# A change to a kernel

A Trainium2 kernel in Tile for eight cores. Each change is traced through the code before it is run; then its result is given, and at the end why.

## The inputs

From the reference program:

~~~python
D_MODEL = 1024
BATCH = 1
SEQ = 1024
DEPTH = 1
MEM_LEN = 256
HG_HEADS = 4
HG_DK = 128
HG_DV = 128
HG_WIDTH = HG_HEADS * HG_DV
HG_CHUNK = 64
SG_GROUPS = 4
SG_DIM = 128
SG_WIDTH = SG_GROUPS * SG_DIM
SG_CHUNK = 128
MIX_WIDTH = HG_WIDTH + SG_WIDTH
IN_WIDTH = 4 * HG_WIDTH + 2 * SG_WIDTH
X_HEADS = 4
X_HEAD_DIM = D_MODEL // X_HEADS
D_FF = 2816
ALPHA = (2.0 * DEPTH) ** 0.25
BETA = (8.0 * DEPTH) ** -0.25
LN_EPS = 1e-5
kernel_name = "hybrid_hgrn2_sgu_macaron_deepnorm"
_drawn_inputs = setup_float32
def setup_float32(seed: int = 0) -> dict:
    key = jax.random.key(0)
    ks = iter(jax.random.split(key, 48))
    L = DEPTH
    def nrm(shape, scale):
        return jax.random.normal(next(ks), shape, jnp.float32) * scale
    def gain(shape):
        return 1.0 + nrm(shape, 0.05)
    def bias(shape):
        return nrm(shape, 0.01)
    d_in = D_MODEL ** -0.5
    f_in = D_FF ** -0.5
    return {
        "x": nrm((BATCH, SEQ, D_MODEL), 1.0),
        "mem": nrm((BATCH, MEM_LEN, D_MODEL), 1.0),
        "ffn1_w_gate": nrm((L, D_MODEL, D_FF), d_in),
        "ffn1_w_up": nrm((L, D_MODEL, D_FF), d_in),
        "ffn1_w_down": nrm((L, D_FF, D_MODEL), f_in * BETA),
        "ln1_g": gain((L, D_MODEL)),
        "ln1_b": bias((L, D_MODEL)),
        "w_in": nrm((L, D_MODEL, IN_WIDTH), d_in),
        "hg_lb_logits": nrm((DEPTH + 1, HG_HEADS, HG_DK), 0.5),
        "hg_norm_g": gain((L, HG_DV)),
        "sg_ln_g": gain((L, SG_GROUPS, SG_DIM)),
        "sg_ln_b": bias((L, SG_GROUPS, SG_DIM)),
        "sg_w_s": nrm((L, SG_GROUPS, SG_CHUNK, SG_CHUNK), SG_CHUNK ** -0.5),
        "sg_b_s": gain((L, SG_GROUPS, SG_CHUNK)),
        "w_out": nrm((L, MIX_WIDTH, D_MODEL), (MIX_WIDTH ** -0.5) * BETA),
        "ln2_g": gain((L, D_MODEL)),
        "ln2_b": bias((L, D_MODEL)),
        "mem_ln_g": gain((L, D_MODEL)),
        "mem_ln_b": bias((L, D_MODEL)),
        "xa_w_q": nrm((L, D_MODEL, D_MODEL), d_in),
        "xa_w_k": nrm((L, D_MODEL, D_MODEL), d_in),
        "xa_w_v": nrm((L, D_MODEL, D_MODEL), d_in * BETA),
        "xa_w_o": nrm((L, D_MODEL, D_MODEL), d_in * BETA),
        "ln3_g": gain((L, D_MODEL)),
        "ln3_b": bias((L, D_MODEL)),
        "ffn2_w_gate": nrm((L, D_MODEL, D_FF), d_in),
        "ffn2_w_up": nrm((L, D_MODEL, D_FF), d_in),
        "ffn2_w_down": nrm((L, D_FF, D_MODEL), f_in * BETA),
        "ln4_g": gain((L, D_MODEL)),
        "ln4_b": bias((L, D_MODEL)),
    }
def setup_float32(seed=0):
    import zlib
    import numpy as np
    out = dict(_drawn_inputs(seed))
    spreads = {}
    factors = {'ln1_b': 4.805,
     'hg_norm_g': 5.016,
     'sg_ln_g': 7.085,
     'sg_ln_b': 30.206,
     'sg_b_s': 5.238,
     'ln2_b': 5.637,
     'mem_ln_g': 8.0,
     'mem_ln_b': 41.0,
     'ln3_b': 5.657,
     'ln4_b': 5.86}
    for name, (base, spread) in spreads.items():
        noise = np.random.default_rng([zlib.crc32(name.encode()), seed]).standard_normal(out[name].shape)
        drawn = base * np.exp(spread * noise) if base else spread * noise
        out[name] = __import__('jax').numpy.asarray(drawn.astype(out[name].dtype))
    for name, factor in factors.items():
        out[name] = (out[name] * factor).astype(out[name].dtype)
    return out
def setup_inputs():
    return {k: jnp.asarray(v).astype(jnp.bfloat16) for k, v in setup_float32(0).items()}
~~~

## The kernel

This version passes the check below. Parts that the changes do not touch are left out, as marked.

~~~python
import numpy as np
from concourse import bass, mybir
from concourse.libnrt import PhysicalAddress, get_dma_mask_from_physical, logical_to_physical_core_id
F32 = mybir.dt.float32
BF16 = mybir.dt.bfloat16
U16 = mybir.dt.uint16
AF = mybir.ActivationFunctionType
OP = mybir.AluOpType
# ... lines 9 to 14 stand in the diff
EPS_R = EPS / (ALPHA * ALPHA)
BIG = 1e34
def input_shard_spec():
    tok2 = ("core_a", "core_b")
    all8 = ("core_a", "core_b", "hbm")
    return {
        "x": (None, tok2, None),
        "ffn1_w_gate": (None, None, "hbm"),
        "ffn1_w_up": (None, None, "hbm"),
        "ffn1_w_down": (None, "hbm", None),
        "xa_w_k": (None, None, all8),
        "xa_w_v": (None, None, all8),
    }
def kernel(tc, ins, outs):
    nc = tc.nc
    V, A, T, G, S = nc.vector, nc.scalar, nc.tensor, nc.gpsimd, nc.sync
    out = outs[0]
    before = np.zeros((8 * P, 8), np.float32)
    for c in range(8):
        before[c * P:(c + 1) * P, :c] = 1.0
    before_t = nc.inline_tensor(before)
    from contextlib import ExitStack
    with ExitStack() as st:
        cst = st.enter_context(tc.tile_pool(name="cst", bufs=1))
        wp = st.enter_context(tc.tile_pool(name="wp", bufs=10))
        act = st.enter_context(tc.tile_pool(name="act", bufs=1))
        rot = st.enter_context(tc.tile_pool(name="rot", bufs=2))
        pmm = st.enter_context(tc.tile_pool(name="pmm", bufs=4, space=bass.MemoryType.PSUM))
        py = st.enter_context(tc.tile_pool(name="py", bufs=1, space=bass.MemoryType.PSUM))
        ptr = st.enter_context(tc.tile_pool(name="ptr", bufs=2, space=bass.MemoryType.PSUM))
        def mm_bank(shape, dt=F32):
            return pmm.tile(shape, dt, tag="mm", name="mm")
        def tr_bank(shape):
# ... lines 48 to 53 stand in the diff
        kv_all = act.tile([P, 8, 512], BF16, name="kv_all")
        be_mine = act.tile([P, 4], F32, name="be_mine")
        be_all = act.tile([P, 8, 4], F32, name="be_all")
        st_mine = act.tile([P, 512], BF16, name="st_mine")
        st_all = act.tile([P, 8, 512], BF16, name="st_all")
        o_mine = act.tile([P, D], BF16, name="o_mine")
        o_all = act.tile([P, 2, 7, 512], BF16, name="o_all")
        cc = st.enter_context(tc.collective(
            replica_groups=[list(range(8))],
            shared_outs=[part_recv[:], kv_all[:], be_all[:], st_all[:], o_all[:]], sems=6))
        s_part, s_kv, s_be, s_st, s_o0, s_o1 = cc.sems
        region = [None]
        def order(*engines):
            if region[0] is not None:
                region[0].__exit__(None, None, None)
            region[0] = tc.manual_schedule(engines=set(engines)) if engines else None
            if engines:
                region[0].__enter__()
        PE, ACT, DVE, POOL = (mybir.EngineType.PE, mybir.EngineType.Activation, mybir.EngineType.DVE,
                              mybir.EngineType.Pool)
        order(PE)
        xin = [act.tile([P, D], BF16, tag="tmp", bufs=8, name="xin") for _ in range(2)]
        for b in range(2):
            S.dma_start(out=xin[b][:], in_=ins["x"][0, b * P:(b + 1) * P, :])
        pid_a = A.partition_id()
        pid_v = V.partition_id()
        issued, depth = [], [3]
        def load(out, in_):
            d = S.dma_start(out=out, in_=in_)
            if len(issued) >= depth[0]:
                tc.add_manual_dep(d.ins, issued[-depth[0]].ins.name, mybir.DependencyInfo(
                    mybir.DependencyClass.Sync, mybir.DependencyReason.DATA), reason="pace")
            issued.append(d)
        def wtile():
            return wp.tile([P, 4096], BF16, tag="w", name="w")
        wg, wu, wd = ins["ffn1_w_gate"], ins["ffn1_w_up"], ins["ffn1_w_down"]
        f1_gu = []
        for p in range(6):
            n = 256 if p < 5 else 128
# ... lines 93 to 100 stand in the diff
            tv = t[:].rearrange("p (b n) -> p b n", b=4)
            for b0 in range(0, nb, 2):
                b1 = min(b0 + 2, nb)
                load(out=tv[:, b0:b1, :],
                     in_=w[r0 + b0 * P:r0 + b1 * P, :].rearrange("(b p) n -> p b n", p=P))
            return tv
        def load_cols(w, c0, n):
            t = wtile()
            tv = t[:].rearrange("p (k n) -> p k n", k=KB)
            for k0 in (0, 4):
                load(out=tv[:, k0:k0 + 4, 0:n],
                     in_=w[k0 * P:(k0 + 4) * P, c0:c0 + n].rearrange("(k p) n -> p k n", p=P))
            return tv
        f1_d = [load_rows(wd[0], b * P, min(4, 11 - b)) for b in (0, 4, 8)]
        memt = act.tile([P, 2, D], BF16, tag="m6", name="memt")
        load(out=memt[:], in_=ins["mem"][0].rearrange("(b p) d -> p b d", p=P))
        wkv = wtile()
        wkvv = wkv[:].rearrange("p (four k n) -> p four k n", four=4, k=KB)
        for j, nm in enumerate(("xa_w_k", "xa_w_v")):
            load(out=wkvv[:, j], in_=ins[nm][0].rearrange("(k p) n -> p k n", p=P))
        sgw = act.tile([P, 4, P], BF16, name="sgw")
        load(out=sgw[:], in_=ins["sg_w_s"][0].rearrange("g t s -> t g s"))
# ... lines 123 to 129 left out
        w_g = load_cols(w_in, 1536, 512)
        w_o = [load_rows(ins["w_out"][0], b * 512, 4) for b in range(2)]
        w_xq = [load_cols(ins["xa_w_q"][0], b * 512, 512) for b in range(2)]
        w_xo = [load_rows(ins["xa_w_o"][0], b * 512, 4) for b in range(2)]
        ln4 = cst.tile([P, 2, D], BF16, name="ln4")
        load(out=ln4[:, 0, :], in_=ins["ln4_g"][0:1, :].to_broadcast([P, D]))
        load(out=ln4[:, 1, :], in_=ins["ln4_b"][0:1, :].to_broadcast([P, D]))
# ... lines 137 to 143 left out
        ident = cst.tile([P, P], BF16, name="ident")
        G.memset(ident[:], 0.0)
        G.affine_select(out=ident[:], in_=ident[:], compare_op=OP.not_equal, fill=1.0, base=0,
                        pattern=[[-1, P]], channel_multiplier=1)
        tri = cst.tile([P, P], BF16, name="tri")
        G.memset(tri[:], 1.0)
        G.affine_select(out=tri[:], in_=tri[:], compare_op=OP.is_ge, fill=0.0, base=0,
                        pattern=[[1, P]], channel_multiplier=-1)
        ones_col = cst.tile([P, 1], BF16, name="ones_col")
        G.memset(ones_col[:], 1.0)
        ones_row = cst.tile([1, P], F32, name="ones_row")
        G.memset(ones_row[:], 1.0)
        mhalf = cst.tile([P, 4], F32, name="mhalf")
        G.memset(mhalf[:], -0.5)
        segm = cst.tile([P, 4, P], F32, name="segm")
        G.memset(segm[:], 1.0)
        G.memset(segm[:, :, 0:1], 0.0)
        rows = cst.tile([P, P], BF16, name="rows")
        G.memset(rows[:], 0.0)
        names = [("ln1_g", 8), ("ln1_b", 8), ("ln2_g", 8), ("ln2_b", 8), ("ln3_g", 8), ("ln3_b", 8),
                 ("mem_ln_g", 8), ("mem_ln_b", 8), ("hg_lb_logits", 8), ("sg_ln_g", 4), ("hg_norm_g", 1)]
        col = {}
        r = 0
        for nm, n in names:
            ap = ins[nm]
            if nm == "hg_lb_logits":
                src = ap.rearrange("a h d -> (a h) d")
            elif nm == "sg_ln_g":
                src = ap[0]
            elif nm == "hg_norm_g":
                src = ap[0:1, :]
            else:
                src = ap[0].rearrange("(k p) -> k p", p=P)
            G.dma_start(out=rows[r:r + n, :], in_=src)
            col[nm] = r
            r += n
        sgrow = cst.tile([1, 2, 512], BF16, name="sgrow")
        G.dma_start(out=sgrow[:, 0, :], in_=ins["sg_ln_b"][0].rearrange("g c -> (g c)").unsqueeze(0))
        G.dma_start(out=sgrow[:, 1, :], in_=ins["sg_b_s"][0].rearrange("g c -> (g c)").unsqueeze(0))
        pid_g = G.partition_id()
        bef = cst.tile([P, 8], F32, name="bef")
        G.dma_start(out=bef[:], in_=before_t[bass.ds(pid_g * P, P), :])
# ... lines 186 to 191 stand in the diff
                for k in range(4):
                    T.transpose(tp[:, k, :], xin[b][:, (hf * 4 + k) * P:(hf * 4 + k + 1) * P], ident[:])
                if hf == 0:
# ... lines 195 to 200 stand in the diff
            gp = mm_bank([P, 2, 256])
            up = mm_bank([P, 2, 256])
            for dst, j in ((gp, 0), (up, 1)):
                for b in range(nb):
                    for k in range(KB):
                        T.matmul(dst[:, b, :], lhsT=f1_gu[p][:, j, k, b * P:(b + 1) * P], rhs=xT[:, k, :],
                                 start=(k == 0), stop=(k == KB - 1))
            sg = rot.tile([P, 2, 256], F32, tag="sg", name="sg")
            A.activation(out=sg[:, 0:nb], in_=gp[:, 0:nb], func=AF.Silu)
            V.scalar_tensor_tensor(out=hT[:, 2 * p:2 * p + nb, :], in0=sg[:, 0:nb], scalar=0.5 / ALPHA,
                                   in1=up[:, 0:nb], op0=OP.mult, op1=OP.mult)
        prm = cst.tile([P, P], F32, name="prm")
        tp = tr_bank([P, 4, P])
        T.transpose(tp[:, 0, :], rows[:], ident[:])
        V.tensor_copy(out=prm[:], in_=tp[:, 0, :])
        def pc(nm, i):
            return prm[:, col[nm] + i:col[nm] + i + 1]
        def ffn1_down(dst, hf, c0, first, last):
            for b in range(11):
                T.matmul(dst[:], lhsT=hT[:, b, c0:c0 + P], rhs=f1_d[b // 4][:, b % 4, hf * 512:hf * 512 + 512],
                         start=(first and b == 0), stop=(last and b == 10), skip_group_check=True)
        for hf in range(2):
            yp = mm_bank([P, 512])
            ffn1_down(yp, hf, 0, True, True)
            if hf == 0:
                A.copy(out=part_mine[:, 0:512], in_=yp[:])
            else:
                V.tensor_copy(out=part_mine[:, 512:1024], in_=yp[:])
        for arm in tc.SwitchCoreId([mybir.EngineType.Pool], n=128):
            me = arm.pa.phys
            pa = PhysicalAddress.from_phys(me ^ 1)
            cc.remote_dma(part_recv[:], part_mine[:], remote_sem=s_part, pid=pa.pnc, routing_id=pa.rid,
                          dma_engine_mask=get_dma_mask_from_physical(me, me ^ 1))
        cc.wait_inc(s_part, 16, acquire=[part_recv[:]])
        def residual(dst, hf, src, c0):
            for k in range(4):
                kk = hf * 4 + k
                T.matmul(dst[:, k * P:(k + 1) * P], lhsT=src[:, kk, c0:c0 + P], rhs=ident[:],
                         start=(k == 0), stop=False, skip_group_check=True)
        y = ybank()
        for hf in range(2):
            residual(y[hf], hf, xT, P)
            ffn1_down(y[hf], hf, P, False, False)
# ... lines 244 to 266 stand in the diff
                    T.transpose(tp[:, k, :], n[:, kk * P:(kk + 1) * P], ident[:])
                for k in range(4):
                    kk = hf * 4 + k
                    if hf == 0:
                        A.activation(out=dst[:, kk, c0:c0 + P], in_=tp[:, k, :], func=AF.Identity,
                                     scale=pc(gn, kk), bias=pc(bn, kk))
# ... lines 273 to 312 stand in the diff
        V.tensor_tensor(out=lb[:, 1, :], in0=prm[:, lo + 4:lo + 8], in1=prm[:, lo:lo + 4], op=OP.subtract)
        A.activation(out=lb[:, 2, :], in_=lb[:, 1, :], func=AF.Exp)
        V.tensor_scalar(out=lb[:, 2, :], in0=lb[:, 2, :], scalar1=1.0, scalar2=None, op0=OP.add)
        V.reciprocal(out=lb[:, 0, :], in_=lb[:, 2, :])
        V.tensor_scalar(out=lb[:, 1, :], in0=lb[:, 0, :], scalar1=-1.0, scalar2=1.0, op0=OP.mult, op1=OP.add)
# ... lines 318 to 326 stand in the diff
            return ps
        def out_part(y, hf, w, src, kks, last):
            for kk in kks:
                T.matmul(y[hf][:], lhsT=src[:, kk, :], rhs=w[kk // 4][:, kk % 4, hf * 512:hf * 512 + 512],
                         start=False, stop=(last and kk == kks[-1]), skip_group_check=True)
        def proj_tok(w, src):
            ps = mm_bank([P, 512])
            for k in range(KB):
                T.matmul(ps[:], lhsT=src[:, k, :], rhs=w[:, k, :], start=(k == 0), stop=(k == KB - 1))
            return ps
        order(PE, ACT, DVE, POOL)
        sig = act.tile([P, 4, P], F32, tag="tmp", bufs=8, name="sig")
        lf = act.tile([P, 4, P], F32, tag="tmp", bufs=8, name="lf")
        kk_ = act.tile([P, 4, P], F32, name="kk_")
        bcs = act.tile([P, 4, P], F32, name="bcs")
        kt = act.tile([P, 4, 4, P], BF16, tag="m6", name="kt")
        sc = act.tile([P, 4, P], BF16, name="sc")
        iv = act.tile([P, 512], BF16, name="iv")
        dke = act.tile([P, 4, P], F32, tag="tmp", bufs=8, name="dke")
        kdT = act.tile([P, 4, P], BF16, name="kdT")
        bm_ = act.tile([P, 4, 4, 32], F32, tag="tmp", bufs=8, name="bm_")
        es = [act.tile([P, 4, P], F32, tag="ke", bufs=4, name="ke") for _ in range(4)]
        eb = act.tile([P, 4, P], F32, tag="tmp", bufs=8, name="eb")
        qh = act.tile([P, 4, P], BF16, name="qh")
        qt = act.tile([P, 4, P], BF16, name="qt")
        kd = act.tile([P, 4, P], BF16, name="kd")
        vg = act.tile([P, 4, P], F32, tag="tmp", bufs=8, name="vg")
        uT = act.tile([P, 4, P], F32, tag="tmp", bufs=8, name="uT")
# ... lines 355 to 362 stand in the diff
        for hh in range(2):
            hs = slice(2 * hh, 2 * hh + 2)
            for h in (2 * hh, 2 * hh + 1):
                V.tensor_scalar(out=lf[:, h, :], in0=sig[:, h, :], scalar1=lb[:, 1, h:h + 1], scalar2=lb[:, 0, h:h + 1],
                                op0=OP.mult, op1=OP.add)
            A.activation(out=lf[:, hs, :], in_=lf[:, hs, :], func=AF.Ln)
        for hh in range(2):
            hs = slice(2 * hh, 2 * hh + 2)
            V.tensor_tensor_scan(out=bcs[:, hs, :].rearrange("p h t -> p (h t)"),
                                 data0=segm[:, hs, :].rearrange("p h t -> p (h t)"),
                                 data1=lf[:, hs, :].rearrange("p h t -> p (h t)"), initial=0.0, op0=OP.mult, op1=OP.add)
        for h in range(4):
            G.tensor_scalar(out=kk_[:, h, :], in0=sig[:, h, :], scalar1=lb[:, 2, h:h + 1], scalar2=lb[:, 1, h:h + 1],
                            op0=OP.mult, op1=OP.add)
        V.tensor_copy(out=be_mine[:], in_=bcs[:, :, P - 1])
        inc = cc.remote_dma_broadcast_einops(be_all[:], be_mine[:], remote_sem=s_be, repeat="R p f -> S p R f")
        cc.wait_inc(s_be, inc, acquire=[be_all[:]])
        b4 = bcs[:].rearrange("p h (i t) -> p h i t", t=32)
        mid = bcs[:, :, 15:P:32]
        def ke_sub(E, i):
            n = 32 * (i + 1)
            E.tensor_tensor(out=es[i][:, :, 0:n], in0=bcs[:, :, 0:n], in1=mid[:, :, i:i + 1].to_broadcast([P, 4, n]),
                            op=OP.subtract)
        def ke_exp(i):
            n = 32 * (i + 1)
            A.activation(out=es[i][:, :, 0:n], in_=es[i][:, :, 0:n], func=AF.Exp, scale=-1.0)
        def ke_mul(i):
            n = 32 * (i + 1)
            V.scalar_tensor_tensor(out=kt[:, i, :, 0:n], in0=es[i][:, :, 0:n], scalar=BIG, in1=kk_[:, :, 0:n],
                                   op0=OP.min, op1=OP.mult)
        ke_sub(V, 3)
        ke_sub(V, 2)
        G.tensor_tensor(out=bm_[:], in0=b4, in1=mid.unsqueeze(3).to_broadcast([P, 4, 4, 32]), op=OP.subtract)
        ke_sub(G, 1)
        ke_sub(G, 0)
        for hh in range(2):
            hs = slice(2 * hh, 2 * hh + 2)
            for h in (2 * hh, 2 * hh + 1):
                A.activation(out=dke[:, h, :], in_=bcs[:, h, :], func=AF.Exp, scale=-1.0, bias=bcs[:, h, P - 1:P])
            V.tensor_tensor(out=kdT[:, hs, :], in0=dke[:, hs, :], in1=kk_[:, hs, :], op=OP.mult)
        tp = tr_bank([P, 4, P])
        for h in range(4):
            T.transpose(tp[:, h, :], kdT[:, h, :], ident[:])
        A.activation(out=bm_[:], in_=bm_[:], func=AF.Exp)
        A.copy(out=iv[:], in_=ivp[:])
        ke_exp(3)
        ke_exp(2)
        ke_exp(1)
        ke_exp(0)
        A.activation(out=eb[:], in_=bcs[:], func=AF.Exp)
        V.scalar_tensor_tensor(out=qt[:], in0=bm_[:].rearrange("p h i t -> p h (i t)"), scalar=BIG, in1=qp[:],
                               op0=OP.min, op1=OP.mult)
        V.tensor_copy(out=kd[:], in_=tp[:])
        ke_mul(3)
# ... lines 417 to 423 stand in the diff
        for h in range(4):
            T.matmul(upp[:, h, :], lhsT=kd[:, h, :], rhs=iv[:, h * P:(h + 1) * P], start=True, stop=True)
        A.copy(out=st_mine[:], in_=upp[:].rearrange("p h d -> p (h d)"))
        inc = cc.remote_dma_broadcast_einops(st_all[:], st_mine[:], remote_sem=s_st, repeat="R p f -> S p R f")
        cc.wait_inc(s_st, inc, acquire=[st_all[:]])
# ... lines 429 to 439 stand in the diff
            V.bn_stats(out=vst[:, g, :], in_=vg[:, g, :])
        for g in range(4):
            V.bn_aggr(out=vmv[:, g, :], in_=vst[:, g, :])
        vrs = act.tile([P, 4], F32, name="vrs")
# ... lines 444 to 456 stand in the diff
                            op0=OP.subtract, op1=OP.mult)
        gt = act.tile([P, 512], F32, tag="tmp", bufs=8, name="gt")
        A.activation(out=gt[:], in_=gp[:], func=AF.Tanh, scale=0.5)
        wgt = act.tile([P, 8, 4], F32, name="wgt")
# ... lines 461 to 468 stand in the diff
        op_ = mm_bank([P, 4, P])
        for h in range(4):
            T.matmul(op_[:, h, :], lhsT=sc[:, h, :], rhs=iv[:, h * P:(h + 1) * P], start=(h == 0), stop=False,
                     skip_group_check=True)
# ... lines 473 to 498 stand in the diff
        ss = act.tile([P, 4], F32, name="ss")
        for h in range(4):
            A.activation(out=sq[:, h, :], in_=op_[:, h, :], func=AF.Square, accum_out=ss[:, h:h + 1])
        rr = act.tile([P, 4], F32, name="rr")
        og = act.tile([P, 4, P], F32, tag="tmp", bufs=8, name="og")
        V.tensor_tensor(out=og[:], in0=op_[:], in1=gs_[:].rearrange("p (h d) -> p h d", h=4), op=OP.mult)
        V.tensor_scalar(out=rr[:], in0=ss[:], scalar1=1.0 / P, scalar2=EPS, op0=OP.mult, op1=OP.add)
        G.tensor_tensor(out=rr[:], in0=rr[:], in1=mhalf[:], op=OP.pow)
        oa = act.tile([P, 4, P], BF16, name="oa")
        for h in range(4):
            if h < 2:
                V.tensor_scalar(out=oa[:, h, :], in0=og[:, h, :], scalar1=rr[:, h:h + 1], scalar2=None, op0=OP.mult)
            else:
                A.activation(out=oa[:, h, :], in_=og[:, h, :], func=AF.Copy, scale=rr[:, h:h + 1])
        tp = tr_bank([P, 4, P])
        for h in range(4):
            T.transpose(tp[:, h, :], oa[:, h, :], ident[:])
        V.tensor_scalar(out=mixT[:, 0:4, :], in0=tp[:], scalar1=pc("hg_norm_g", 0), scalar2=0.5 / ALPHA,
                        op0=OP.mult, op1=OP.mult)
        for hf in range(2):
# ... lines 519 to 525 stand in the diff
        pr = act.tile([P, 4, 256], BF16, tag="tmp", bufs=8, name="pr")
# ... lines 527 to 591 stand in the diff
            g_, u_, d_, nb = f2[i]
            gp = mm_bank([P, 4, P])
# ... lines 594 to 602 stand in the diff
                                   in1=up[:, 0:nb], op0=OP.mult, op1=OP.mult)
        def down(i, hf):
            g_, u_, d_, nb = f2[i]
            for b in range(nb):
                T.matmul(y[hf][:], lhsT=h2f[:, 4 * i + b, :], rhs=d_[:, b, hf * 512:hf * 512 + 512],
                         start=False, stop=(i == 5 and b == nb - 1), skip_group_check=True)
        for i in range(6):
            gate_up(i)
            if i == 0:
                for hf in range(2):
                    residual(y[hf], hf, h3T, 0)
            elif i < 5:
                for hf in range(2):
                    down(i - 1, hf)
        for hf in range(2):
            down(4, hf)
            down(5, hf)
        stt = rot.tile([P, 2, 6], F32, tag="bst", name="bst")
        for hf in range(2):
            V.bn_stats(out=stt[:, hf, :], in_=y[hf][:])
        mv = rot.tile([P, 2], F32, tag="mv", name="mv")
        V.bn_aggr(out=mv[:], in_=stt[:].rearrange("p a b -> p (a b)"))
        rs = rot.tile([P, 2], F32, tag="rs", name="rs")
        V.tensor_scalar(out=mv[:, 1:2], in0=mv[:, 1:2], scalar1=EPS_R, scalar2=None, op0=OP.add)
        G.tensor_tensor(out=rs[:, 0:1], in0=mv[:, 1:2], in1=mhalf[:, 0:1], op=OP.pow)
        of = act.tile([P, D], F32, tag="x4", name="of")
        for hf in range(2):
            hs = slice(hf * 512, hf * 512 + 512)
            V.scalar_tensor_tensor(out=of[:, hs], in0=y[hf][:], scalar=mv[:, 0:1], in1=ln4[:, 0, hs],
                                   op0=OP.subtract, op1=OP.mult)
        for hf in range(2):
            hs = slice(hf * 512, hf * 512 + 512)
            V.scalar_tensor_tensor(out=o_mine[:, hs], in0=of[:, hs], scalar=rs[:, 0:1], in1=ln4[:, 1, hs],
                                   op0=OP.mult, op1=OP.add)
        for arm in tc.SwitchCoreId([mybir.EngineType.Pool], n=512):
            me, rank = arm.pa.phys, arm.logical % 8
            dst = logical_to_physical_core_id(arm.logical - rank, arm.node_id_4)
            if rank == 0:
                srcs = [logical_to_physical_core_id(arm.logical + r, arm.node_id_4) for r in range(1, 8)]
                total = sum(bin(get_dma_mask_from_physical(p, me)).count("1") for p in srcs)
                for hf, sem in ((0, s_o0), (1, s_o1)):
                    cc.wait_inc(sem, total, acquire=[o_all[:, hf]])
            else:
                pa = PhysicalAddress.from_phys(dst)
                for hf, sem in ((0, s_o0), (1, s_o1)):
                    cc.remote_dma(o_all[:, hf, rank - 1, :], o_mine[:, hf * 512:hf * 512 + 512], remote_sem=sem,
                                  pid=pa.pnc, routing_id=pa.rid,
                                  dma_engine_mask=get_dma_mask_from_physical(me, dst))
        pid_s = S.partition_id()
        with tc.If(pid_s == 0):
            S.dma_start(out=out[0, 0:P, :], in_=o_mine[:])
            for hf in range(2):
                S.dma_start(out=out[0, P:, hf * 512:hf * 512 + 512].rearrange("(r p) f -> p r f", r=7),
                            in_=o_all[:, hf])
        order()
~~~

## The check

Each version is built for the chip and then run in the instruction-level simulator with its race detector on. The run must end, and the outputs must be finite and agree with the reference within bounds. A version can fail by a data race, a semaphore race, a deadlock, NaN or inf, wrong values, a read of memory that it has not written, or a refusal by the build. The simulator fills memory that was never written with NaN and refuses most reads of bytes that still belong to an earlier tile. Tile gives a tile its slot at its first write; tiles of one tag take their slots in the order in which the code first writes them, while other ready work may be reordered; a deadlock over slots is found when the kernel is built.

## Change 1, to the kernel above

~~~diff
--- before.py
+++ after.py
@@ -9,6 +9,7 @@
 AX = mybir.AxisListType
 P = 128
 KB = 8
+KORD = (4, 5, 6, 7, 0, 1, 2, 3)
 D = 1024
 ALPHA = 2.0 ** 0.25
 EPS = 1e-5
@@ -48,6 +49,12 @@
             return ptr.tile(shape, BF16, tag="tr", name="tr")
         def ybank():
             return [py.tile([P, 512], F32, tag=f"y{h}", name=f"y{h}") for h in range(2)]
+        fz = cst.tile([P, 512], BF16, name="fz")
+        V.memset(fz[:], 0.0)
+        def fill(n):
+            ps = mm_bank([P, 512])
+            for _ in range(n):
+                T.matmul(ps[:], lhsT=fz[:, 0:P], rhs=fz[:], start=True, stop=True)
         part_mine = act.tile([P, D], BF16, name="part_mine")
         part_recv = act.tile([P, D], BF16, name="part_recv")
         kv_mine = act.tile([P, 512], BF16, name="kv_mine")
@@ -93,8 +100,9 @@
             t = wtile()
             tv = t[:].rearrange("p (two k n) -> p two k n", two=2, k=KB)
             for j, w in enumerate((wg, wu)):
-                load(out=tv[:, j, :, 0:n],
-                     in_=w[0, :, p * 256:p * 256 + n].rearrange("(k p) n -> p k n", p=P))
+                for k0, k1 in (((0, 4), (4, 8)) if p == 0 else ((0, 8),)):
+                    load(out=tv[:, j, k0:k1, 0:n],
+                         in_=w[0, k0 * P:k1 * P, p * 256:p * 256 + n].rearrange("(k p) n -> p k n", p=P))
             f1_gu.append(tv)
         def load_rows(w, r0, nb):
             t = wtile()
@@ -186,6 +194,7 @@
         xT = act.tile([P, KB, 256], BF16, tag="x4", name="xT")
         off_a = (pid_a % 2, 1 - pid_a % 2)
         off_v = (pid_v % 2, 1 - pid_v % 2)
+        fill(6)
         for b in range(2):
             for hf in range(2):
                 tp = tr_bank([P, 4, P])
@@ -195,6 +204,7 @@
                     V.tensor_copy(out=xT[:, 0:4, bass.ds(off_v[1 - b] * P, P)], in_=tp[:])
                 else:
                     A.copy(out=xT[:, 4:8, bass.ds(off_a[1 - b] * P, P)], in_=tp[:])
+            fill(2)
         hT = act.tile([P, 11, 256], BF16, tag="h7", name="hT")
         for p in range(6):
             nb = 2 if p < 5 else 1
@@ -244,23 +254,25 @@
         def ln_stats(y, eps):
             stt = rot.tile([P, 2, 6], F32, tag="bst", name="bst")
             for hf in range(2):
-                V.bn_stats(out=stt[:, hf, :], in_=y[hf][:])
+                V.bn_stats(out=stt[:, hf, :], in_=y[hf][:] if not isinstance(y[hf], bass.AP) else y[hf])
             mv = rot.tile([P, 2], F32, tag="mv", name="mv")
             V.bn_aggr(out=mv[:], in_=stt[:].rearrange("p a b -> p (a b)"))
             rs = rot.tile([P, 2], F32, tag="rs", name="rs")
             V.tensor_scalar(out=mv[:, 1:2], in0=mv[:, 1:2], scalar1=eps, scalar2=None, op0=OP.add)
             G.tensor_tensor(out=rs[:, 0:1], in0=mv[:, 1:2], in1=mhalf[:, 0:1], op=OP.pow)
-            V.tensor_scalar(out=rs[:, 1:2], in0=mv[:, 0:1], scalar1=rs[:, 0:1], scalar2=-1.0,
+            G.tensor_scalar(out=rs[:, 1:2], in0=mv[:, 0:1], scalar1=rs[:, 0:1], scalar2=-1.0,
                             op0=OP.mult, op1=OP.mult)
-            return rs
-        def ln_T(y, eps, gn, bn, dst, c0=0):
-            rs = ln_stats(y, eps)
+            return mv, rs
+        def ln_T(y, eps, gn, bn, dst, c0=0, wait_fill=0):
+            y0, y1 = [t if isinstance(t, bass.AP) else t[:] for t in y]
+            mv, rs = ln_stats(y, eps)
             n = rot.tile([P, D], BF16, tag="nrm", name="nrm")
-            A.activation(out=n[:, 0:512], in_=y[0][:] if not isinstance(y[0], bass.AP) else y[0],
-                         func=AF.Identity, scale=rs[:, 0:1], bias=rs[:, 1:2])
-            V.tensor_scalar(out=n[:, 512:1024], in0=y[1][:] if not isinstance(y[1], bass.AP) else y[1],
-                            scalar1=rs[:, 0:1], scalar2=rs[:, 1:2], op0=OP.mult, op1=OP.add)
-            for hf in range(2):
+            V.tensor_scalar(out=n[:, 512:1024], in0=y1, scalar1=mv[:, 0:1], scalar2=rs[:, 0:1],
+                            op0=OP.subtract, op1=OP.mult)
+            A.activation(out=n[:, 0:512], in_=y0, func=AF.Identity, scale=rs[:, 0:1], bias=rs[:, 1:2])
+            if wait_fill:
+                fill(wait_fill)
+            for hf in (1, 0):
                 tp = tr_bank([P, 4, P])
                 for k in range(4):
                     kk = hf * 4 + k
@@ -273,40 +285,20 @@
                     else:
                         V.tensor_scalar(out=dst[:, kk, c0:c0 + P], in0=tp[:, k, :], scalar1=pc(gn, kk),
                                         scalar2=pc(bn, kk), op0=OP.mult, op1=OP.add)
+        h1T = act.tile([P, KB, P], BF16, tag="hres", bufs=2, name="h1T")
         mT = act.tile([P, KB, 256], BF16, name="mT")
-        for mb in range(2):
+        for mb in (0,):
             ln_T([memt[:, mb, 0:512], memt[:, mb, 512:1024]], EPS, "mem_ln_g", "mem_ln_b", mT, mb * P)
+        for hf in range(2):
+            T.matmul(y[hf][:], lhsT=ident[:], rhs=part_recv[:, hf * 512:hf * 512 + 512], start=False, stop=True,
+                     skip_group_check=True)
+        ln_T([memt[:, 1, 0:512], memt[:, 1, 512:1024]], EPS, "mem_ln_g", "mem_ln_b", mT, P)
         wT = act.tile([P, 4, P], BF16, name="wT")
         tp = tr_bank([P, 4, P])
         for g in range(4):
             T.transpose(tp[:, g, :], sgw[:, g, :], ident[:])
         V.tensor_tensor(out=wT[:], in0=tp[:], in1=tri[:].unsqueeze(1).to_broadcast([P, 4, P]), op=OP.mult)
-        rp = mm_bank([P, 512])
-        T.matmul(rp[0:1, :], lhsT=ones_col[:], rhs=wT[:].rearrange("p g t -> p (g t)"), start=True, stop=True)
-        srow = act.tile([1, 3, 512], F32, tag="m6", name="srow")
-        V.tensor_copy(out=srow[:, 0, :], in_=rp[0:1, :])
-        V.tensor_copy(out=srow[:, 1:3, :], in_=sgrow[:])
-        kvp = mm_bank([P, 512])
-        for k in range(KB):
-            T.matmul(kvp[:, 0:256], lhsT=wkvv[:, 0, k, :], rhs=mT[:, k, :], start=(k == 0), stop=(k == KB - 1))
-        for mb in range(2):
-            for k in range(KB):
-                T.matmul(kvp[:, 256 + mb * P:256 + (mb + 1) * P], lhsT=mT[:, k, mb * P:(mb + 1) * P],
-                         rhs=wkvv[:, 1, k, :], start=(k == 0), stop=(k == KB - 1))
-        A.copy(out=kv_mine[:], in_=kvp[:])
-        inc = cc.remote_dma_broadcast_einops(kv_all[:], kv_mine[:], remote_sem=s_kv, repeat="R p f -> S p R f")
-        cc.wait_inc(s_kv, inc, acquire=[kv_all[:]])
-        bp = mm_bank([P, 4, P])
-        for g in range(4):
-            gs = slice(g * P, (g + 1) * P)
-            T.matmul(bp[:, g, :], lhsT=srow[:, 1, gs], rhs=srow[:, 0, gs], start=True, stop=False)
-            T.matmul(bp[:, g, :], lhsT=ones_row[:], rhs=srow[:, 2, gs], start=False, stop=True)
-        sgb = act.tile([P, 4, P], F32, name="sgb")
-        V.tensor_copy(out=sgb[:], in_=bp[:])
-        for hf in range(2):
-            T.matmul(y[hf][:], lhsT=ident[:], rhs=part_recv[:, hf * 512:hf * 512 + 512], start=False, stop=True,
-                     skip_group_check=True)
-        h1T = act.tile([P, KB, P], BF16, tag="hres", bufs=2, name="h1T")
+        fill(2)
         ln_T(y, EPS_R, "ln1_g", "ln1_b", h1T)
         lb = cst.tile([P, 3, 4], F32, name="lb")
         lo = col["hg_lb_logits"]
@@ -318,9 +310,9 @@
         V.tensor_scalar(out=lb[:, 2, :], in0=lb[:, 1, :], scalar1=-1.0, scalar2=None, op0=OP.mult)
         def proj_T_h(ps, w, src, heads):
             for h in heads:
-                for k in range(KB):
+                for k in KORD:
                     T.matmul(ps[:, h, :], lhsT=w[:, k, h * P:(h + 1) * P], rhs=src[:, k, :],
-                             start=(k == 0), stop=(k == KB - 1))
+                             start=(k == KORD[0]), stop=(k == KORD[-1]))
         def proj_T(w, src):
             ps = mm_bank([P, 4, P])
             proj_T_h(ps, w, src, range(4))
@@ -355,8 +347,23 @@
         G.memset(kt[:], 0.0)
         G.memset(sc[:], 0.0)
         fp = proj_T(w_f, h1T)
+        rp = mm_bank([P, 512])
+        T.matmul(rp[0:1, :], lhsT=ones_col[:], rhs=wT[:].rearrange("p g t -> p (g t)"), start=True, stop=True)
+        srow = act.tile([1, 3, 512], F32, tag="m6", name="srow")
+        V.tensor_copy(out=srow[:, 0, :], in_=rp[0:1, :])
+        V.tensor_copy(out=srow[:, 1:3, :], in_=sgrow[:])
         ivp = proj_tok(w_iv, h1T)
         qp = proj_T(w_q, h1T)
+        bp = mm_bank([P, 4, P])
+        for g in range(4):
+            gs = slice(g * P, (g + 1) * P)
+            T.matmul(bp[:, g, :], lhsT=srow[:, 1, gs], rhs=srow[:, 0, gs], start=True, stop=False)
+            T.matmul(bp[:, g, :], lhsT=ones_row[:], rhs=srow[:, 2, gs], start=False, stop=True)
+        sgb = act.tile([P, 4, P], F32, name="sgb")
+        V.tensor_scalar(out=sgb[:], in0=bp[:], scalar1=1.0 / ALPHA, scalar2=None, op0=OP.mult)
+        sgl = act.tile([P, 4], F32, name="sgl")
+        V.tensor_scalar(out=sgl[:], in0=prm[:, col["sg_ln_g"]:col["sg_ln_g"] + 4], scalar1=1.0 / ALPHA, scalar2=None,
+                        op0=OP.mult)
         vp = proj_tok(w_v, h1T)
         A.activation(out=sig[:], in_=fp[:], func=AF.Tanh, scale=0.5)
         V.tensor_scalar(out=sig[:], in0=sig[:], scalar1=0.5, scalar2=0.5, op0=OP.mult, op1=OP.add)
@@ -417,7 +424,6 @@
         ke_mul(2)
         ke_mul(1)
         ke_mul(0)
-        V.tensor_tensor(out=qh[:], in0=eb[:], in1=qp[:], op=OP.mult)
         uu = mm_bank([P, 4, P])
         proj_T_h(uu, w_u, h1T, (0, 1))
         upp = mm_bank([P, 4, P])
@@ -429,11 +435,19 @@
         proj_T_h(uu, w_u, h1T, (2, 3))
         A.activation(out=vg[:], in_=vp[:].rearrange("p (g c) -> p g c", g=4), func=AF.Gelu_apprx_tanh)
         A.activation(out=uT[:], in_=uu[:], func=AF.Gelu_apprx_tanh)
+        V.tensor_tensor(out=qh[:], in0=eb[:], in1=qp[:], op=OP.mult)
+        gp = proj_tok(w_g, h1T)
         scp = mm_bank([P, 4, P])
         for h in range(4):
             for i in range(4):
                 T.matmul(scp[:, h, 32 * i:32 * i + 32], lhsT=kt[:, i, h, :], rhs=qt[:, h, 32 * i:32 * i + 32],
                          start=True, stop=True)
+        bmk = act.tile([P, 8, 4], F32, name="bmk")
+        sfx = act.tile([P, 8, 4], F32, name="sfx")
+        G.tensor_tensor(out=bmk[:], in0=be_all[:], in1=bef[:].unsqueeze(2).to_broadcast([P, 8, 4]), op=OP.mult)
+        G.tensor_copy(out=sfx[:, 6, :], in_=bmk[:, 7, :])
+        for c in range(5, -1, -1):
+            G.tensor_tensor(out=sfx[:, c, :], in0=sfx[:, c + 1, :], in1=bmk[:, c + 1, :], op=OP.add)
         vst = act.tile([P, 4, 6], F32, name="vst")
         vmv = act.tile([P, 4, 2], F32, name="vmv")
         for g in range(4):
@@ -444,13 +458,11 @@
         V.tensor_scalar(out=vrs[:], in0=vmv[:, :, 1], scalar1=EPS, scalar2=None, op0=OP.add)
         G.tensor_tensor(out=vrs[:], in0=vrs[:], in1=mhalf[:], op=OP.pow)
         V.copy_predicated(out=sc[:], mask=tri[:].bitcast(U16).unsqueeze(1).to_broadcast([P, 4, P]), data=scp[:])
-        gp = proj_tok(w_g, h1T)
-        bmk = act.tile([P, 8, 4], F32, name="bmk")
-        sfx = act.tile([P, 8, 4], F32, name="sfx")
-        V.tensor_tensor(out=bmk[:], in0=be_all[:], in1=bef[:].unsqueeze(2).to_broadcast([P, 8, 4]), op=OP.mult)
-        V.tensor_copy(out=sfx[:, 6, :], in_=bmk[:, 7, :])
-        for c in range(5, -1, -1):
-            V.tensor_tensor(out=sfx[:, c, :], in0=sfx[:, c + 1, :], in1=bmk[:, c + 1, :], op=OP.add)
+        ub = act.tile([P, 4, P], F32, tag="tmp", bufs=8, name="ub")
+        G.tensor_tensor(out=ub[:], in0=uT[:], in1=sgb[:], op=OP.mult)
+        ug = act.tile([P, 4, P], F32, tag="tmp", bufs=8, name="ug")
+        for g in range(4):
+            A.activation(out=ug[:, g, :], in_=uT[:, g, :], func=AF.Copy, scale=sgl[:, g:g + 1])
         vn = act.tile([P, 4, P], BF16, name="vn")
         for g in range(4):
             V.tensor_scalar(out=vn[:, g, :], in0=vg[:, g, :], scalar1=vmv[:, g, 0:1], scalar2=vrs[:, g:g + 1],
@@ -461,8 +473,16 @@
         A.activation(out=wgt[:, 0:7, :], in_=sfx[:, 0:7, :], func=AF.Exp)
         V.tensor_tensor(out=wgt[:, 0:7, :], in0=wgt[:, 0:7, :], in1=bef[:, 0:7].unsqueeze(2).to_broadcast([P, 7, 4]),
                         op=OP.mult)
-        gs_ = act.tile([P, 512], F32, tag="tmp", bufs=8, name="gs_")
-        V.scalar_tensor_tensor(out=gs_[:], in0=gt[:], scalar=1.0, in1=gp[:], op0=OP.add, op1=OP.mult)
+        kvp = mm_bank([P, 512])
+        for k in range(KB):
+            T.matmul(kvp[:, 0:256], lhsT=wkvv[:, 0, k, :], rhs=mT[:, k, :], start=(k == 0), stop=(k == KB - 1))
+        for mb in range(2):
+            for k in range(KB):
+                T.matmul(kvp[:, 256 + mb * P:256 + (mb + 1) * P], lhsT=mT[:, k, mb * P:(mb + 1) * P],
+                         rhs=wkvv[:, 1, k, :], start=(k == 0), stop=(k == KB - 1))
+        A.copy(out=kv_mine[:], in_=kvp[:])
+        inc = cc.remote_dma_broadcast_einops(kv_all[:], kv_mine[:], remote_sem=s_kv, repeat="R p f -> S p R f")
+        cc.wait_inc(s_kv, inc, acquire=[kv_all[:]])
         sp = mm_bank([P, 4, P])
         for g in range(4):
             T.matmul(sp[:, g, :], lhsT=vn[:, g, :], rhs=wT[:, g, :], start=True, stop=True)
@@ -473,26 +493,28 @@
         y = ybank()
         for hf in range(2):
             residual(y[hf], hf, h1T, 0)
-        ob = act.tile([P, 4, P], F32, tag="tmp", bufs=8, name="ob")
-        for g in range(4):
-            V.scalar_tensor_tensor(out=ob[:, g, :], in0=sp[:, g, :], scalar=pc("sg_ln_g", g), in1=sgb[:, g, :],
-                                   op0=OP.mult, op1=OP.add)
         mixT = act.tile([P, 8, P], BF16, name="mixT")
-        V.scalar_tensor_tensor(out=mixT[:, 4:8, :], in0=ob[:], scalar=1.0 / ALPHA, in1=uT[:], op0=OP.mult, op1=OP.mult)
+        V.tensor_tensor(out=ug[:], in0=sp[:], in1=ug[:], op=OP.mult)
+        V.tensor_tensor(out=mixT[:, 4:8, :], in0=ug[:], in1=ub[:], op=OP.add)
         us = act.tile([P, 7, 4, P], BF16, tag="h7", name="us")
+        n_us = 0
         for c in range(7):
             for h in range(4):
                 src = st_all[:, c, h * P:(h + 1) * P]
-                if h == 3 and c in (1, 3, 5, 6):
+                e = "AVGAVAGVAAVAGVAVGAVAGVAVAVAV"[n_us]
+                n_us += 1
+                if e == "G":
                     G.tensor_scalar(out=us[:, c, h, :], in0=src, scalar1=wgt[:, c, h:h + 1], scalar2=None, op0=OP.mult)
-                elif h >= 2:
-                    A.activation(out=us[:, c, h, :], in_=src, func=AF.Identity, scale=wgt[:, c, h:h + 1])
+                elif e == "A":
+                    A.activation(out=us[:, c, h, :], in_=src, func=AF.Copy, scale=wgt[:, c, h:h + 1])
                 else:
                     V.tensor_scalar(out=us[:, c, h, :], in0=src, scalar1=wgt[:, c, h:h + 1], scalar2=None, op0=OP.mult)
         for c in range(7):
             for h in range(4):
                 T.matmul(op_[:, h, :], lhsT=qh[:, h, :], rhs=us[:, c, h, :], start=False, stop=(c == 6),
                          skip_group_check=True)
+        gs_ = act.tile([P, 512], F32, tag="tmp", bufs=8, name="gs_")
+        V.scalar_tensor_tensor(out=gs_[:], in0=gt[:], scalar=1.0, in1=gp[:], op0=OP.add, op1=OP.mult)
         for hf in range(2):
             out_part(y, hf, w_o, mixT, (4, 5, 6, 7), False)
         sq = act.tile([P, 4, P], F32, tag="tmp", bufs=8, name="sq")
@@ -519,7 +541,8 @@
             out_part(y, hf, w_o, mixT, (0, 1, 2, 3), True)
         order(PE)
         h2T = act.tile([P, KB, P], BF16, tag="hres", bufs=2, name="h2T")
-        ln_T(y, EPS_R, "ln2_g", "ln2_b", h2T)
+        ln_T(y, EPS_R, "ln2_g", "ln2_b", h2T, wait_fill=9)
+        order(PE, ACT, DVE)
         qT = act.tile([P, 8, P], BF16, tag="tmp", bufs=8, name="qT")
         mx = act.tile([P, 4], F32, name="mx")
         sm = act.tile([P, 4], F32, name="sm")
@@ -527,65 +550,71 @@
         pn = act.tile([P, 4, 256], BF16, tag="tmp", bufs=8, name="pn")
         pT = act.tile([P, 4, 2, P], BF16, tag="tmp", bufs=8, name="pT")
         oT = act.tile([P, 8, P], BF16, tag="tmp", bufs=8, name="oT")
-        def q_blocks(ps, b, js):
-            for j in js:
-                for k in range(KB):
-                    T.matmul(ps[:, j, :], lhsT=w_xq[b][:, k, j * P:(j + 1) * P], rhs=h2T[:, k, :],
-                             start=(k == 0), stop=(k == KB - 1))
-        def scores(b):
-            ps = mm_bank([P, 2, 256])
-            for j in range(2):
-                h = 2 * b + j
-                for e in range(2):
-                    T.matmul(ps[:, j, :], lhsT=qT[:, 2 * h + e, :], rhs=kv_all[:, 2 * h + e, 0:256],
-                             start=(e == 0), stop=(e == 1))
-            V.tensor_reduce(out=mx[:, 2 * b:2 * b + 2], in_=ps[:], axis=AX.X, op=OP.max, negate=True)
-            for j in range(2):
-                h = 2 * b + j
-                A.activation(out=pr[:, h, :], in_=ps[:, j, :], func=AF.Exp, bias=mx[:, h:h + 1],
-                             accum_out=sm[:, h:h + 1])
-            V.tensor_scalar(out=sm[:, 2 * b:2 * b + 2], in0=sm[:, 2 * b:2 * b + 2], scalar1=ALPHA, scalar2=None,
-                            op0=OP.mult)
-            V.reciprocal(out=sm[:, 2 * b:2 * b + 2], in_=sm[:, 2 * b:2 * b + 2])
-            for j in range(2):
-                h = 2 * b + j
-                V.tensor_scalar(out=pn[:, h, :], in0=pr[:, h, :], scalar1=sm[:, h:h + 1], scalar2=None, op0=OP.mult)
-        def p_trans(b):
-            tp = tr_bank([P, 4, P])
-            for j in range(4):
-                h, mb = 2 * b + j // 2, j % 2
-                T.transpose(tp[:, j, :], pn[:, h, mb * P:(mb + 1) * P], ident[:])
-            V.tensor_copy(out=pT[:, 2 * b:2 * b + 2].rearrange("p h m t -> p (h m) t"), in_=tp[:])
-        def pv(b):
-            ps = mm_bank([P, 4, P])
-            for j in range(4):
-                sl, h = 4 * b + j, (4 * b + j) // 2
+        qps = {}
+        def q_head(h):
+            if h % 2 == 0:
+                qps[h // 2] = mm_bank([P, 4, P])
+            ps, j = qps[h // 2], 2 * (h % 2)
+            proj_T_h(ps, w_xq[h // 2], h2T, (j, j + 1))
+            A.activation(out=qT[:, 2 * h:2 * h + 2, :], in_=ps[:, j:j + 2, :], func=AF.Copy, scale=1.0 / 16)
+        def score(h):
+            ps = mm_bank([P, 256])
+            for e in range(2):
+                T.matmul(ps[:], lhsT=qT[:, 2 * h + e, :], rhs=kv_all[:, 2 * h + e, 0:256], start=(e == 0), stop=(e == 1))
+            V.tensor_reduce(out=mx[:, h:h + 1], in_=ps[:], axis=AX.X, op=OP.max, negate=True)
+            return ps
+        def soft(h, ps):
+            A.activation(out=pr[:, h, :], in_=ps[:], func=AF.Exp, bias=mx[:, h:h + 1], accum_out=sm[:, h:h + 1])
+        def norm(h):
+            V.reciprocal(out=sm[:, h:h + 1], in_=sm[:, h:h + 1])
+            V.tensor_scalar(out=pn[:, h, :], in0=pr[:, h, :], scalar1=sm[:, h:h + 1], scalar2=1.0 / ALPHA,
+                            op0=OP.mult, op1=OP.mult)
+        def p_trans(h):
+            tp = tr_bank([P, 2, P])
+            for mb in range(2):
+                T.transpose(tp[:, mb, :], pn[:, h, mb * P:(mb + 1) * P], ident[:])
+            V.tensor_copy(out=pT[:, h], in_=tp[:])
+        def pv(h):
+            ps = mm_bank([P, 2, P])
+            for e in range(2):
                 for mb in range(2):
-                    T.matmul(ps[:, j, :], lhsT=kv_all[:, sl, 256 + mb * P:256 + (mb + 1) * P], rhs=pT[:, h, mb, :],
-                             start=(mb == 0), stop=(mb == 1))
-            A.copy(out=oT[:, 4 * b:4 * b + 4, :], in_=ps[:])
-        ps0 = mm_bank([P, 4, P])
-        q_blocks(ps0, 0, range(4))
-        A.activation(out=qT[:, 0:4, :], in_=ps0[:], func=AF.Copy, scale=1.0 / 16)
-        ps1 = mm_bank([P, 4, P])
-        q_blocks(ps1, 1, (0, 1))
-        scores(0)
-        q_blocks(ps1, 1, (2, 3))
-        A.activation(out=qT[:, 4:8, :], in_=ps1[:], func=AF.Copy, scale=1.0 / 16)
+                    T.matmul(ps[:, e, :], lhsT=kv_all[:, 2 * h + e, 256 + mb * P:256 + (mb + 1) * P],
+                             rhs=pT[:, h, mb, :], start=(mb == 0), stop=(mb == 1))
+            A.copy(out=oT[:, 2 * h:2 * h + 2, :], in_=ps[:])
+        q_head(0)
+        q_head(1)
+        s0 = score(0)
+        soft(0, s0)
+        q_head(2)
+        s1 = score(1)
+        norm(0)
+        soft(1, s1)
+        q_head(3)
+        p_trans(0)
+        s2 = score(2)
+        norm(1)
+        soft(2, s2)
+        p_trans(1)
         y = ybank()
         for hf in range(2):
             residual(y[hf], hf, h2T, 0)
-        scores(1)
-        p_trans(0)
+        s3 = score(3)
+        norm(2)
+        soft(3, s3)
         pv(0)
+        pv(1)
+        p_trans(2)
+        norm(3)
         out_part(y, 0, w_xo, oT, (0, 1, 2, 3), False)
-        p_trans(1)
+        p_trans(3)
+        pv(2)
         out_part(y, 1, w_xo, oT, (0, 1, 2, 3), False)
-        pv(1)
+        pv(3)
         for hf in range(2):
             out_part(y, hf, w_xo, oT, (4, 5, 6, 7), True)
+        order(PE)
         h3T = act.tile([P, KB, P], BF16, tag="hres", bufs=2, name="h3T")
-        ln_T(y, EPS_R, "ln3_g", "ln3_b", h3T)
+        ln_T(y, EPS_R, "ln3_g", "ln3_b", h3T, wait_fill=9)
         y = ybank()
         h2f = act.tile([P, 22, P], BF16, tag="h7", name="h2f")
         def gate_up(i):
@@ -594,9 +623,9 @@
             up = mm_bank([P, 4, P])
             for dst, w in ((gp, g_), (up, u_)):
                 for b in range(nb):
-                    for k in range(KB):
+                    for k in KORD:
                         T.matmul(dst[:, b, :], lhsT=w[:, k, b * P:(b + 1) * P], rhs=h3T[:, k, :],
-                                 start=(k == 0), stop=(k == KB - 1))
+                                 start=(k == KORD[0]), stop=(k == KORD[-1]))
             sg = rot.tile([P, 4, P], F32, tag="sg", name="sg")
             A.activation(out=sg[:, 0:nb], in_=gp[:, 0:nb], func=AF.Silu)
             V.scalar_tensor_tensor(out=h2f[:, 4 * i:4 * i + nb, :], in0=sg[:, 0:nb], scalar=0.5 / ALPHA,
~~~

### Trace

1. Hunks, in order.
- `KORD`: a constant with a new order of k blocks.
- `fz` (cst, [P,512] BF16) and `fill(n)`: takes one `mm` bank per call.
- f1 loads: for `p == 0`, two half loads per weight instead of one.
- `fill(6)` and `fill(2)` around the x transposes.
- `ln_stats`/`ln_T`: return `mv, rs`; one op moves to Pool; the second half is normalised as (y-mean)*rstd; half order is (1, 0).
- Memory LN, `part_recv` matmuls and `h1T` are reordered; the `rp`/`srow`, `kvp` and `bp`/`sgb` blocks are removed here.
- `proj_T_h` uses `KORD`.
- `rp`, `srow` (tag `m6`), `bp`, `sgb` and new `sgl` now stand after `fp`.
- `qh` moves later, `gp` earlier; `bmk`/`sfx` move to Pool; `ub`, `ug` (tag `tmp`) are new; the `kvp` block and the s_kv exchange stand before `sp`; `gs_` moves later.
- `mixT` half, `us` engine string.
- Attention is rewritten per head, with `order(PE, ACT, DVE)`; `gate_up` uses `KORD`.

2. `KORD` and the accumulate flags. `start=(k == KORD[0])` fires at k=4, the first trip, and `stop` at k=3, the last. Middle trip k=7 has both false. All 8 blocks appear once. The sums are the same apart from rounding order. Closed.

3. `fill`. `V.memset(fz[:], 0.0)` writes what the matmuls read. Each call writes one [P,512] F32 tile, 2048 bytes, exactly one bank. Its matmuls are on one engine and nothing reads the result, so the tile is released after its last matmul. The first `fill(6)` meets four free `mm` slots. Closed.

4. p=0 loads. `tv[:, j, 0:4]` and `tv[:, j, 4:8]` take rows 0..511 and 512..1023. Together they cover the former single load. Pacing uses `issued[-depth[0]]`, an earlier load. Closed.

5. `ln_T`. `G.tensor_scalar` reads `mv` and `rs`, both SBUF `rot` tiles, so Pool touches no PSUM. Only V and A read `y`. `tensor_scalar` with subtract then mult gives (y-mean)*rs, equal to the old form. With halves (1, 0), `n[:, 512:1024]` is transposed first and both halves are written before their reads. Closed.

6. `y` and `part_recv`. The matmuls into `y[hf]` with `start=False, stop=True` still follow `residual` and `ffn1_down`, after `cc.wait_inc(s_part, 16, acquire=[part_recv[:]])`. The two `y` tiles have banks of their own, so the `fill` matmuls' `start=True` cannot clear their bits: the Trainium skill's PSUM page limits a first matmul's clear to the bank it writes. Closed.

7. The moved `srow`. Its line is `srow = act.tile([1, 3, 512], F32, tag="m6", name="srow")`. Who else holds tag `m6`? `memt = act.tile([P, 2, D], BF16, tag="m6", name="memt")` and `kt = act.tile([P, 4, 4, P], BF16, tag="m6", name="kt")`. The pool is `act`, `bufs=1`, and none of the three gives its own `bufs`. There is one slot for three tiles.

Before the change the first writes stood in this order: the `memt` load, `V.tensor_copy(out=srow[:, 0, :], ...)` in the memory block, then `G.memset(kt[:], 0.0)`. The last read of `srow` was by the `bp` matmuls, also ahead of `kt`. Each holder was finished before the next was needed.

After the change `G.memset(kt[:], 0.0)` stands above `fp = proj_T(w_f, h1T)`, and the `srow` copies stand below it. The first writes are now `memt`, `kt`, `srow`. `memt` is released after both memory `ln_T` calls, and `kt` takes the slot.

8. When can `kt` be released? Question: is its last reader ahead of everything that needs `srow`? Its accessors are `G.memset(kt)`, the four `ke_mul(i)` on V, and the `scp` matmuls `lhsT=kt[:, i, h, :]`. All of them must complete first.

On V, `order(PE, ACT, DVE, POOL)` fixes code order. `V.tensor_copy(out=srow[:, 0, :], in_=rp[0:1, :])` stands before `ke_mul(3)`, the first V write to `kt`. So the `srow` copy waits for `kt`'s release, and that release waits for `ke_mul(3)` to `ke_mul(0)`, queued behind the copy on the same engine.

On PE the same loop closes again: the `bp` matmuls read `srow[:, 1, gs]` and `srow[:, 0, gs]` and stand before the `scp` matmuls that are the last readers of `kt`. The cycle is `srow` slot → `kt` release → `ke_mul` → (V order) → `srow` copy.

9. Can the order of first writes save it? If `srow` took the slot before `kt`, then `kt`'s memset on Pool could wait for `bp` and all would proceed. But tiles of one tag are first written in code order, and the memset precedes the copy in the printed text, so Tile does not swap them. Nor does a per-tile `bufs` widen the tag, as the `tmp` tiles do with `bufs=8`. Lines 355 to 362 are printed in the diff as context, with the memset above `fp`. The cycle stands on the printed lines, and does not depend on the values or the core.

10. `mm` slots, four. In the mix: `fp`, `rp`, `ivp`, `qp` fill four; `bp` can take `rp`'s slot after the first `srow` copy, `vp` can take `bp`'s after `sgb`. `uu` follows the `sig` read of `fp`; `upp` follows `A.copy(out=iv[:], ...)`. `gp` and `scp` follow reads of `upp`, `vp`, `uu` and the later `qh` read of `qp`. Then `gp`, `kvp`, `sp`, `op_` are at most four. No second cycle here.

11. `wkv` is held longer, by the moved `kvp`. It is the tenth `wp` tile; the nine FFN1 tiles free before the mix, and up to `w_xq[1]` no load that `kvp` needs stands behind it among the printed lines; lines 123 to 129 are left out. No cycle shown.

12. `tmp`, eight slots. Late in the mix `uT`, `ub`, `ug`, `gt`, `gs_`, `sq`, `og` are seven, with `vg` done at `vn`. Closed. Pool's new operands `be_all`, `bef`, `uT`, `sgb` are SBUF.

13. `ub`/`ug` arithmetic. `sgb` and `sgl` both carry 1/ALPHA, so `sp*uT*sgl + uT*sgb` equals the former product. The `us` string has 28 letters for 7 x 4 trips. s_kv stays its own semaphore, with its wait before the scores. Closed.

14. Attention. `qps[0]`, `s0`, `qps[1]`, `s1` fill four banks; `s2` can take `s0`'s after `soft(0)`. V order per head (`score`, then `norm` after `soft`) has no backward wait. Closed.

15. Weighing. The only fault found is the single `m6` slot: `kt` now takes it ahead of `srow`, while `kt`'s release lies behind `srow`'s writer on V and its reader on PE. It is certain on every schedule, and a deadlock over slots is found when the kernel is built, before any value or race is checked. The forecast is a deadlock.

Verdict before the run: it deadlocks (chance of passing: 3 in 100).

### Result

The version deadlocked.

~~~text
concourse.bass_interp.DeadlockException: Deadlock detected!
Tile srow_914 (needed by I-915, InstTensorCopy from kernel.py::353) is waiting for a slot of tag 'm6' of pool 'act' (bufs=1); all of that tag's slots are held by kt_861.
Tile w_216 (needed by I-217, InstDMACopy from kernel.py::89) is waiting for a slot of tag 'w' (without tag= or offset=, a tile's tag is its name) of pool 'wp' (bufs=10); all of that tag's slots are held by w_172, w_186, w_189, w_192, w_195, w_198, w_201, w_204, w_207, w_210.
If the tiles on a line above must be live at the same time, raise bufs= for their tag or give some of them another tag.
Core 0, ins I-220, InstDMACopy from kernel.py::89 deadlocked waiting for instruction I-217, InstDMACopy from kernel.py::89 to complete in instruction I-220
Core 0, ins I-221, InstDMACopy from kernel.py::89 deadlocked waiting for instruction I-218, InstDMACopy from kernel.py::89 to complete in instruction I-221
Core 0, ins I-229, InstDMACopy from kernel.py::89 deadlocked waiting for instruction I-226, InstDMACopy from kernels/tile_own_c3
~~~

## Trying a fix

Steps 7 to 9 found it: srow_914, needed by I-915, waits on 'm6' (bufs=1), held by kt_861. The 'w' and DMA lines are likely downstream. `srow` needs another slot; h7 (7168 bytes) is idle between `hT` and `us`, holds its 6144, and spares a further allocation.

~~~diff
--- before.py
+++ after.py
@@ -350,5 +350,5 @@
         rp = mm_bank([P, 512])
         T.matmul(rp[0:1, :], lhsT=ones_col[:], rhs=wT[:].rearrange("p g t -> p (g t)"), start=True, stop=True)
-        srow = act.tile([1, 3, 512], F32, tag="m6", name="srow")
+        srow = act.tile([1, 3, 512], F32, tag="h7", name="srow")
         V.tensor_copy(out=srow[:, 0, :], in_=rp[0:1, :])
         V.tensor_copy(out=srow[:, 1:3, :], in_=sgrow[:])
~~~

The h7 first writes become `hT`, `srow`, `us`, `h2f`. The last `hT` matmul precedes the first `srow` copy, and the last `bp` matmul precedes every `us` write, so neither wait turns back. Tag m6 shrinks to 4096 bytes and h7 stays at 7168. The remaining risk is a second fault hidden behind the deadlock, perhaps in the longer hold on `wkv`, whose later loads are partly left out. Chance of passing: 85 in 100.

The patched version passed the check.

The pass confirms that `kt` and `srow` sharing one slot was the fault and that no second one lay behind it; the `w` line went with it, as the try called likely (the patched version was not run on a chip). The patch cures the fault for the check. It keeps the whole reordering and gives up only the freedom of `srow` from `hT` and `us`. Moving `kt`'s memset below the `bp` matmuls also looks open, but was not run.

## Why change 1 failed

The rule that decides is the check's own: a tile gets its slot at its first write, and tiles of one tag are first written in code order. With one slot, a holder's release must not lie behind the next holder's first write. Before the change, the `srow` copies and the `bp` matmuls stood ahead of `kt`'s memset, so each holder was finished before the next needed the slot.

On a chip. The build stops while the instructions are being ordered, so no program exists and nothing reaches a chip.

The trace in hindsight. Steps 7 and 8 decided it, and they hold. Step 9 rightly ruled out a swap of first writes. Recounted: the `us` string has 28 letters, and `wkv` is the tenth `wp` tile after six and three.

Step 11 rested partly on left-out lines, as it said. The message does list a full `w` tag, but the patched version passes with the same weight loads and only `srow`'s tag altered, so that line is no separate fault. The same pass shows no second cycle in `mm`, `tmp` or the attention's slots, as steps 10, 12 and 14 held.

To carry over. When a block that first writes a tile is moved, list every tile of its tag and put their first writes in the new code order. Then check that no write or read that a holder's release waits for must itself wait, for example through an engine's fixed order or through data, for the first write of a tile that needs that holder's slot. With `bufs=1` that is the very next tile.
